# A change to a kernel

A Trainium2 kernel in Tile for eight cores. Each change is traced through the code before it is run; then its result is given, and at the end why.

## The inputs

From the reference program:

~~~python
D_MODEL = 2048
BATCH = 1
SEQ = 256
DEPTH = 2
N_MIXERS = 2
EPS = 1e-6
CONV_WIDTH = 4
SSD_EXPAND = 2
SSD_D_INNER = SSD_EXPAND * D_MODEL
SSD_HEAD_DIM = 64
SSD_HEADS = SSD_D_INNER // SSD_HEAD_DIM
SSD_GROUPS = 8
SSD_HEADS_PER_GROUP = SSD_HEADS // SSD_GROUPS
SSD_D_STATE = 128
SSD_CHUNK = 128
SSD_BC_WIDTH = SSD_GROUPS * SSD_D_STATE
SSD_CONV_DIM = SSD_D_INNER + 2 * SSD_BC_WIDTH
SSD_PROJ = SSD_D_INNER + SSD_CONV_DIM + SSD_HEADS
ML_D_INNER = 2 * D_MODEL
ML_HEADS = 8
ML_V_DIM = ML_D_INNER // ML_HEADS
ML_QK_DIM = ML_V_DIM // 2
ML_QK_WIDTH = 2 * ML_HEADS * ML_QK_DIM
ML_CHUNK = 64
ML_PROJ = ML_QK_WIDTH + 3 * ML_D_INNER + 2 * ML_HEADS
N_SSD = (DEPTH + 1) // 2
N_ML = DEPTH // 2
kernel_name = "hybrid_ssd_mlstm_adaln_trunk"
F32 = jnp.float32
~~~

The reference program's inputs, by name, type and shape, before any split over the cores:

~~~text
x: bfloat16 [1, 256, 2048]
c: bfloat16 [1, 2048]
norm_w: bfloat16 [2, 2048]
ada_w: bfloat16 [2, 2048, 6144]
ada_b: bfloat16 [2, 6144]
ssd_w_in: bfloat16 [1, 2048, 10304]
ssd_conv_w: bfloat16 [1, 4, 6144]
ssd_conv_b: bfloat16 [1, 6144]
ssd_dt_bias: bfloat16 [1, 64]
ssd_a_log: bfloat16 [1, 64]
ssd_d: bfloat16 [1, 64]
ssd_norm_w: bfloat16 [1, 4096]
ssd_w_out: bfloat16 [1, 4096, 2048]
ml_w_in: bfloat16 [1, 2048, 16400]
ml_conv_w: bfloat16 [1, 4, 4096]
ml_conv_b: bfloat16 [1, 4096]
ml_igate_b: bfloat16 [1, 8]
ml_fgate_b: bfloat16 [1, 8]
ml_norm_w: bfloat16 [1, 4096]
ml_w_out: bfloat16 [1, 4096, 2048]
final_norm_w: bfloat16 [2048]
~~~

## The kernel

This version passes the check below. Parts that the changes do not touch are left out, as marked.

~~~python
from concourse import mybir
import concourse.bass as bass
BF = mybir.dt.bfloat16
F32 = mybir.dt.float32
AF = mybir.ActivationFunctionType
ALU = mybir.AluOpType
AX = mybir.AxisListType
ALL = ("core_a", "core_b", "hbm")
GROUPS = [list(range(8))]
EPS = 1e-6
def input_shard_spec():
    return {
        "ssd_w_out": (None, ALL, None),
        "ml_w_out": (None, ALL, None),
        "ssd_norm_w": (None, ALL),
        "ml_norm_w": (None, ALL),
        "ssd_dt_bias": (None, ALL),
        "ssd_a_log": (None, ALL),
        "ssd_d": (None, ALL),
        "ml_igate_b": (None, ALL),
        "ml_fgate_b": (None, ALL),
    }
def kernel(tc, ins, outs):
    nc = tc.nc
    pe, act, dve, pool, sp = nc.tensor, nc.scalar, nc.vector, nc.gpsimd, nc.sync
    ds = bass.ds
    pid = nc.sync.partition_id()
    apid = nc.scalar.partition_id()
# ... lines 29 to 32 left out
    with stack:
        cst = stack.enter_context(tc.sbuf_pool(name="cst", bufs=1))
# ... lines 35 to 37 left out
        psY = stack.enter_context(tc.psum_pool(name="psY", bufs=1))
        psS = stack.enter_context(tc.psum_pool(name="psS", bufs=2))
        def acc_t():
            return psA.tile([128, 4, 128], F32, name="acc")
        def mm_t():
            return psM.tile([128, 512], F32, name="mm")
        def sm_t():
            return psS.tile([128, 512], F32, name="sm")
        def wchunk():
            return wp.tile([128, 16, 256], BF, name="wch")
        def t_(shape, dt, name, tag=None):
            return cst.tile(shape, dt, name=name, tag=tag or name)
        def tt(out, a, b, op):
            return dve.tensor_tensor(out=out, in0=a, in1=b, op=op)
        def sts(out, a, s, op0, b, op1):
            return dve.scalar_tensor_tensor(out=out, in0=a, scalar=s, in1=b, op0=op0, op1=op1)
        ET = mybir.EngineType
# ... lines 55 to 81 left out
        rows2 = t_([64, 128], BF, "rows2")
# ... lines 83 to 93 left out
        ab = ins["ada_b"].rearrange("l (s c) -> l s c", s=3)
        def ada_bias(l):
            act.dma_start(out=rowsE[0:6, :],
                          in_=ab[l, :, ds(apid * 256, 256)].rearrange("s (j f) -> s j f", f=128))
# ... lines 98 to 104 left out
        xv = ins["x"][0].rearrange("(t p) d -> p t d", p=128)
        sp.dma_start(out=xt[0][:], in_=xv[:, 0, :])
        ada = [ins["ada_w"][l].rearrange("(k p) c -> p k c", p=128) for l in range(2)]
        lds = []
        def load_ada(l, s, parts=4):
            w = wchunk()
            n = 16 // parts
            for h in range(parts):
                lds.append(sp.dma_start(out=w[:, n * h:n * h + n, :],
                                        in_=ada[l][:, n * h:n * h + n, ds(pid * 256 + s * 2048, 256)]))
            return w
        w_sc0 = load_ada(0, 1)
        w_sh0 = load_ada(0, 0)
        sp.dma_start(out=xt[1][:], in_=xv[:, 1, :])
        pool.dma_start(out=rows[16:32, :], in_=ins["ssd_conv_w"][0, :, ds(gpid * 512, 512)].rearrange("k (j f) -> k j f", f=128))
        cwb = ins["ssd_conv_w"][0, :, 4096:6144].rearrange("k (b c) -> b k c", b=2)
        pool.dma_start(out=rows[32:40, :], in_=cwb[:, :, ds(gpid * 128, 128)])
        pool.dma_start(out=rows[40:42, :], in_=ins["ssd_conv_b"][0, 4096:6144].rearrange("(b c) -> b c", b=2)[:, ds(gpid * 128, 128)])
        pool.dma_start(out=brow[0:1, 24:536], in_=ins["ssd_conv_b"][0:1, ds(gpid * 512, 512)])
        pool.dma_start(out=rows[42:46, :], in_=ins["ssd_norm_w"].rearrange("l (j f) -> (l j) f", f=128))
        xo = t_([32, 2048], BF, "xo", "eBB")
        for h in range(2):
            pool.dma_start(out=xo[16 * h:16 * h + 16, :], in_=ins["x"][0, ds(gpid * 16 + 128 * h, 16), :])
        def dep(inst, on, sync, reason):
            nm = lambda x: getattr(x, "ins", x)
            tc.add_manual_dep(nm(inst), nm(on).name, mybir.DependencyInfo(
                mybir.DependencyClass.Sync if sync else mybir.DependencyClass.NoSync, mybir.DependencyReason.DATA), reason=reason)
        Wi = ins["ssd_w_in"][0].rearrange("(k p) c -> p k c", p=128)
        Wm = ins["ml_w_in"][0].rearrange("(k p) c -> p k c", p=128)
        w_dt = t_([128, 16, 8], BF, "w_dt")
        sp.dma_start(out=w_dt[:], in_=Wi[:, :, ds(pid * 8 + 10240, 8)])
        def load_cols(W, off, stride):
            w = wchunk()
            for h in range(4):
                lds.append(sp.dma_start(out=w[:, 4 * h:4 * h + 4, :], in_=W[:, 4 * h:4 * h + 4, ds(pid * stride + off, 256)]))
            return w
        i0 = len(lds)
        w_x = [load_cols(Wi, 4096 + 256 * i, 512) for i in range(2)]
        ident = t_([128, 128], BF, "ident")
        dve.tensor_copy(ident[:], identf[:])
        tiny = t_([1, 2], F32, "tiny")
        def preload(f):
            act.activation(tiny[0:1, 0:1], nhalf[0:1, 0:1], f)
        cs = t_([16, 128], F32, "cs")
# ... lines 149 to 153 left out
        tt(c2[:, :, 1], ps[:, 0:16], c2[:, :, 0], ALU.subtract)
        def gemv(ps, off, w):
            for j in range(2):
                for k in range(16):
                    o = 2 * (off + j)
                    pe.matmul(ps[:, o:o + 2], w[:, k, j * 128:(j + 1) * 128], c2[:, k, :], start=(k == 0), stop=(k == 15))
        def exchange(dst, src, stream, **kw):
            with tc.collective(replica_groups=GROUPS, shared_outs=[dst], sems=1, stream=stream) as cc:
                inc = cc.remote_dma_broadcast_einops(dst, src, remote_sem=cc.sems[0], **kw)
                cc.wait_inc(cc.sems[0], inc, acquire=[dst])
                return cc.last_trigger
        def fold2(out, ps, n, bias):
            v = ps[:, 0:2 * n].rearrange("p (c two) -> p c two", two=2)
            tt(out, v[:, :, 0], bias, ALU.add)
            tt(out, out, v[:, :, 1], ALU.add)
# ... lines 169 to 174 left out
        def colscale(out, col, n=128):
            dg = t_([128, 128], F32, "dg")
            dve.tensor_scalar(out=dg[0:n, 0:n], in0=identf[0:n, 0:n], scalar1=col, scalar2=None, op0=ALU.mult)
            pe.matmul(out, onesf[0:n, :], dg[0:n, 0:n], start=True, stop=True)
        def x_square(h):
            junk = t_([128, 2048], BF, "junk", ("eAA", "eAB")[h])
            act.activation(junk[:], xt[h][:], AF.Square, accum_out=ssx[:, h:h + 1])
        def x_rstd(h):
            dve.tensor_scalar(out=ssx[:, h:h + 1], in0=ssx[:, h:h + 1], scalar1=1.0 / 2048, scalar2=EPS, op0=ALU.mult, op1=ALU.add)
            powx.append(pool.tensor_tensor(out=rx[:, h:h + 1], in0=ssx[:, h:h + 1], in1=nhalf[:], op=ALU.pow))
        def x_bc_mm(h):
            ps = sm_t()
            colscale(ps[:, 0:128], rx[:, h:h + 1])
            return ps
        def x_bcast(h):
            ps = x_bc_mm(h)
            dve.tensor_copy(rbs[h][:], ps[:, 0:128])
        def x_tr(h, kk, eng):
            ps = mm_t()
            for k2 in range(4):
                k = 4 * kk + k2
                pe.matmul(ps[:, 128 * k2:128 * k2 + 128], xt[h][:, k * 128:k * 128 + 128], ident[:], start=True, stop=True)
            v = ps[:].rearrange("p (a b) -> p a b", a=4)
            o = xTr[:, 4 * kk:4 * kk + 4, 128 * h:128 * h + 128]
            if eng is act:
                act.copy(o, v)
            else:
                dve.tensor_copy(o, v)
        def x_norm(h, kks=range(4)):
            for kk in kks:
                tt(xnT[h][kk // 2][:, 4 * (kk % 2):4 * (kk % 2) + 4, :], xTr[:, 4 * kk:4 * kk + 4, 128 * h:128 * h + 128],
                   rbs[h][:].unsqueeze(1).to_broadcast([128, 4, 128]), ALU.mult)
        x_square(0)
        x_tr(0, 0, dve)
        x_tr(0, 1, dve)
        x_rstd(0)
        x_tr(0, 2, act)
        x_tr(0, 3, act)
        m0 = t_([128, 4], F32, "m0")
        M0 = t_([128, 8, 4], F32, "M0")
        ps = sm_t()
        pe.matmul(ps[:, 0:16], rowsE[:], ident[0:16, 0:16], start=True, stop=True)
        prm = t_([128, 16], F32, "prm")
        dve.tensor_copy(prm[:], ps[:, 0:16])
        psm = sm_t()
        gemv(psm, 2, w_sc0)
        x_bcast(0)
        gemv(psm, 0, w_sh0)
        x_norm(0, [0, 1])
        fold2(m0[:], psm, 4, prm[:, 0:4])
        sts(m0[:, 2:4], m0[:, 2:4], 1.0, ALU.add, prm[:, 6:8], ALU.mult)
        trig0 = exchange(M0[:], m0[:], "m0", repeat="R p f -> S p R f")
        for p_ in powx:
            dep(trig0, p_, False, "token norms before the exchange")
        dep(lds[i0 + 2], trig0, True, "loads behind the modulation exchange")
        x_square(1)
        x_rstd(1)
        x_norm(0, [2, 3])
        for kk in range(4):
            x_tr(1, kk, act)
        prsT = t_([128, 32], F32, "prs")
        prs = prsT[:]
        hb = t_([128, 8], F32, "hb")
        hcol = t_([8, 2], F32, "hcol")
        dgx = t_([128, 4, 4, 128], BF, "dgx", "dg_c")
        def prs_make():
            ps = sm_t()
            pe.matmul(ps[:, 0:32], rows[0:64, :], ident[0:64, 16:48], start=True, stop=True)
            pe.matmul(ps[:, 32:40], onesb[0:1, :], brow[0:1, 16:24], start=True, stop=True)
            for i in range(2):
                pe.matmul(ps[0:8, 40 + i:41 + i], brow[0:1, 8 * i:8 * i + 8], onesb[0:1, 0:1], start=True, stop=True)
            dve.tensor_copy(prsT[:], ps[:, 0:32])
            dve.tensor_copy(hb[:], ps[:, 32:40])
            dve.tensor_copy(hcol[:], ps[0:8, 40:42])
        def dg_build(js, eng):
            return [eng.tensor_scalar(out=dgx[:, j, k, :], in0=ident[:], scalar1=prs[:, 4 * k + j:4 * k + j + 1], scalar2=None, op0=ALU.mult)
                    for j in js for k in range(4)]
        rb_ps = x_bc_mm(1)
        warm = psY.tile([128, 4, 128], F32, name="yps")
        def warm_up(n):
            for _ in range(n):
                pe.matmul(warm[:], ident[:], negm[:].unsqueeze(1).to_broadcast([128, 4, 128]), start=True, stop=True)
        warm_up(2)
        w_bc = wchunk()
        Wbc = Wi[:, :, 8192:10240].rearrange("p k (b c) -> p k b c", b=2)
        for hf in range(2):
            for b in range(2):
                sp.dma_start(out=w_bc[:, 8 * hf:8 * hf + 8, 128 * b:128 * b + 128], in_=Wbc[:, 8 * hf:8 * hf + 8, b, ds(pid * 128, 128)])
        w_z = [load_cols(Wi, 256 * i, 512) for i in range(2)]
        def load_wout(name):
            Wo = ins[name][0].rearrange("(k p) d -> p k d", p=128)
            res = []
            for i in range(2):
                w = wp.tile([128, 4, 1024], BF, name="wch")
                for h in range(4):
                    lds.append(sp.dma_start(out=w[:, h, :], in_=Wo[:, h, 1024 * i:1024 * i + 1024]))
                res.append(w)
            return res
        sp.dma_start(out=rows2[0:6, :], in_=ab[1, :, ds(pid * 256, 256)].rearrange("s (j f) -> s j f", f=128))
        for qk in range(2):
            sp.dma_start(out=rows2[6 + 8 * qk:14 + 8 * qk, :],
                           in_=ins["ml_conv_w"][0, :, ds(pid * 256 + 2048 * qk, 256)].rearrange("k (j f) -> k j f", f=128))
        mcb = ins["ml_conv_b"][0].rearrange("(q c) -> q c", q=2)
        sp.dma_start(out=rows2[22:26, :], in_=mcb[:, ds(pid * 256, 256)].rearrange("q (j f) -> q j f", f=128))
        sp.dma_start(out=rows2[26:30, :], in_=ins["ml_norm_w"].rearrange("l (j f) -> (l j) f", f=128))
        gbr = t_([1, 2], BF, "gbr")
        sp.dma_start(out=gbr[0:1, 0:1], in_=ins["ml_igate_b"][0:1, :])
        sp.dma_start(out=gbr[0:1, 1:2], in_=ins["ml_fgate_b"][0:1, :])
        w_o1 = load_wout("ssd_w_out")
        w_a1 = [load_ada(0, 2)] + [load_ada(1, s) for s in range(2)]
        iq = len(lds)
        w_q = load_cols(Wm, 0, 256)
        w_k = load_cols(Wm, 2048, 256)
        wgr = t_([128, 16, 16], BF, "wgr")
        sp.dma_start(out=wgr[:], in_=Wm[:, :, 16384:16400])
        w_v = [load_cols(Wm, 4096, 512)]
        iv = len(lds)
        w_v.append(load_cols(Wm, 4096 + 256, 512))
        w_og = [load_cols(Wm, 8192 + 256 * i, 512) for i in range(2)]
        iz = len(lds)
        w_mz = [load_cols(Wm, 12288 + 256 * i, 512) for i in range(2)]
        io = len(lds)
        w_o2 = load_wout("ml_w_out")
        w_g1 = load_ada(1, 2)
        fnr = t_([8, 256], BF, "fnr")
        sp.dma_start(out=fnr[:], in_=ins["final_norm_w"].rearrange("(b f) -> b f", f=256))
        Acol = t_([8, 1], F32, "Acol")
        DI = t_([128, 8, 128], BF, "DI")
        def di_make():
            for h in range(8):
                dve.tensor_scalar(out=DI[:, h, :], in0=ident[:], scalar1=hb[:, h:h + 1], scalar2=None, op0=ALU.mult)
        xres = t_([128, 16, 32], BF, "xres")
        hT = [t_([128, 16, 128], BF, "hT_%d" % h, "hT%d" % h) for h in range(2)]
        def make_h(h, engs):
            last = None
            for k in range(16):
                eng = engs[k % len(engs)]
                r, j = k // 2, k % 2
                o = hT[h][:, k, :]
                if eng is act:
                    act.activation(o, xnT[h][k // 8][:, k % 8, :], AF.Identity, scale=M0[:, r, 2 + j:3 + j], bias=M0[:, r, j:j + 1])
                else:
                    x_ = eng.tensor_scalar(out=o, in0=xnT[h][k // 8][:, k % 8, :], scalar1=M0[:, r, 2 + j:3 + j],
                                           scalar2=M0[:, r, j:j + 1], op0=ALU.mult, op1=ALU.add)
                    if eng is pool:
                        last = x_
            return last
        aW = t_([128, 16, 8], F32, "aW", "sqo")
        sh2 = t_([128, 16, 2], BF, "sh2")
        tt(aW[:].rearrange("p (r j) c -> p r j c", j=2), w_dt[:].rearrange("p (r j) c -> p r j c", j=2),
           M0[:, :, 2:4].unsqueeze(3).to_broadcast([128, 8, 2, 8]), ALU.mult)
        HE = [dve, act, dve, act, dve, dve, act, dve, pool, act, dve, pool, dve, act, dve, pool]
        ph = make_h(0, HE)
        dve.tensor_copy(rbs[1][:], rb_ps[:, 0:128])
        dve.tensor_copy(aWb[:, :, 0:8], aW[:])
        tt(aWb[:, :, 32:40], aW[:], aWb[:, :, 0:8], ALU.subtract)
        dve.tensor_copy(sh2[:, :, 0].rearrange("p (r j) -> p r j", j=2), M0[:, :, 0:2])
        tt(sh2[:, :, 1].rearrange("p (r j) -> p r j", j=2), M0[:, :, 0:2], sh2[:, :, 0].rearrange("p (r j) -> p r j", j=2), ALU.subtract)
        preload(AF.Softplus)
        def dt_mm():
            psd = sm_t()
            psc = sm_t()
            for k in range(16):
                pe.matmul(psd[0:40, 0:256], aWb[:, k, :], xTr[:, k, :], start=(k == 0), stop=(k == 15))
            for k in range(16):
                pe.matmul(psc[0:8, 0:2], w_dt[:, k, :], sh2[:, k, :], start=(k == 0), stop=(k == 15))
            return psd, psc
        dtc = t_([8, 1], F32, "dtc")
        dlo = t_([8, 256], F32, "dlo", "rsum")
        dtr = t_([8, 256], F32, "dtr", "cvb")
        avr = t_([8, 256], F32, "avr", "x1_0")
        acs = t_([8, 256], F32, "acs", "x1_1")
        dts = t_([128, 2, 8], F32, "dts")
        amid = t_([8, 256], BF, "amid")
        ares = t_([8, 2, 256], F32, "ares", "cvq")
        na3 = t_([72, 256], BF, "na3", "xb")
        def proj(w, h_of):
            ps = acc_t()
            for j in range(2):
                for k in range(16):
                    pe.matmul(ps[:, j, :], w[:, k, 128 * j:128 * j + 128], h_of(k), start=(k == 0), stop=(k == 15))
            return ps[:, 0:2, :]
        def h1(h):
            return lambda k: hT[h][:, k, :]
# ... lines 359 to 365 left out
        BLK = {"AA": (0, 0), "AB": (0, 1), "BB": (1, 1)}
        def dt_rest(psd, psc):
            act.copy(dlo[:], psd[32:40, 0:256])
            tt(dtc[:], psc[0:8, 0:1], hcol[:, 0:1], ALU.add)
            tt(dtc[:], psc[0:8, 1:2], dtc[:], ALU.add)
            tt(dlo[:], psd[0:8, 0:256], dlo[:], ALU.add)
            for t in range(2):
                tt(dlo[:, 128 * t:128 * t + 128], dlo[:, 128 * t:128 * t + 128], rbs[t][0:8, :], ALU.mult)
            act.activation(dtr[:], dlo[:], AF.Softplus, bias=dtc[:])
            act.activation(Acol[:], hcol[:, 1:2], AF.Exp)
        def av_make():
            dve.tensor_scalar(out=avr[:], in0=dtr[:], scalar1=Acol[:], scalar2=-1.0, op0=ALU.mult, op1=ALU.mult)
            dve.tensor_tensor_scan(out=acs[:], data0=ones8[:], data1=avr[:], initial=0.0, op0=ALU.mult, op1=ALU.add)
            dve.tensor_copy(a3[0:8, :], acs[:])
            tt(ares[:, 0, :], acs[:], a3[0:8, :], ALU.subtract)
            dve.tensor_copy(amid[:], ares[:, 0, :])
            dve.tensor_copy(a3[32:40, :], ares[:, 0, :])
            tt(ares[:, 1, :], ares[:, 0, :], amid[:], ALU.subtract)
            dve.tensor_copy(a3[64:72, :], ares[:, 1, :])
            dve.tensor_scalar(out=na3[:], in0=a3[:], scalar1=-1.0, scalar2=None, op0=ALU.mult)
        def dts_make():
            ps = sm_t()
            for t in range(2):
                pe.matmul(ps[:, 8 * t:8 * t + 8], dtr[:, 128 * t:128 * t + 128], identf[0:8, 0:8], start=True, stop=True)
            dve.tensor_copy(dts[:], ps[:, 0:16].rearrange("p (t h) -> p t h", t=2))
        def e_blk(nm):
            sb, tb = BLK[nm]
            E_ = t_([128, 8, 128], F32, "E" + nm, "e" + nm)
            for q in range(2):
                ps = mm_t()
                v = ps[:].rearrange("p (a b) -> p a b", a=4)
                pe.matmul(v, na3[:, 128 * sb:128 * sb + 128], i3[:, 4 * q:4 * q + 4].unsqueeze(2).to_broadcast([72, 4, 128]),
                          start=True, stop=False, skip_group_check=True)
                for i in range(4):
                    h = 4 * q + i
                    pe.matmul(v[:, i, :], i3[:, h:h + 1].to_broadcast([72, 128]), a3[:, 128 * tb:128 * tb + 128],
                              start=False, stop=(i == 3 and sb != tb), skip_group_check=True)
                if sb == tb:
                    pe.matmul(v, ident[:], negm[:].unsqueeze(1).to_broadcast([128, 4, 128]),
                              start=False, stop=True, skip_group_check=True)
                act.activation(E_[:, 4 * q:4 * q + 4, :], v, AF.Exp)
            Ed[nm] = E_
        def xres_make():
            ps = mm_t()
            for k in range(16):
                pe.matmul(ps[:, 32 * k:32 * k + 32], xo[:, 128 * k:128 * k + 128], ident[0:32, 0:32], start=True, stop=True)
            act.copy(xres[:].rearrange("p a b -> p (a b)"), ps[:])
        def rms_col(pcol, extra=None):
            col = t_([128, 1], F32, "rcol")
            if extra is None:
                dve.tensor_scalar(out=col[:], in0=pcol, scalar1=1.0 / 512, scalar2=EPS, op0=ALU.mult, op1=ALU.add)
            else:
                sts(col[:], pcol, 1.0 / 512, ALU.mult, extra, ALU.add)
            pool.tensor_tensor(out=col[:], in0=col[:], in1=nhalf[:], op=ALU.pow)
            return col
        def conv(out, src, t0, w, b):
            dve.tensor_scalar(out=out[0], in0=src[0][:, t0:t0 + 128], scalar1=w[0][0], scalar2=b[0], op0=ALU.mult, op1=ALU.add)
            dve.tensor_scalar(out=out[1], in0=src[1][:, t0:t0 + 128], scalar1=w[1][0], scalar2=b[1], op0=ALU.mult, op1=ALU.add)
            for k in range(1, 4):
                for i in range(2):
                    sts(out[i], src[i][:, t0 + k:t0 + k + 128], w[i][k], ALU.mult, out[i], ALU.add)
        def s_x(i, h):
            ps = proj(w_x[i], h1(h))
            act.copy(xpre[:, 2 * i:2 * i + 2, 3 + 128 * h:131 + 128 * h], ps)
        def s_xconv(h):
            t0 = 128 * h
            pc = mm_t()
            pe.matmul(pc[:], onesb[0:1, :], brow[0:1, 24:536], start=True, stop=False, skip_group_check=True)
            for j in range(4):
                for k in range(4):
                    pe.matmul(pc[:, 128 * j:128 * j + 128], xpre[:, j, t0 + k:t0 + k + 128], dgx[:, j, k, :],
                              start=False, stop=(j == 3 and k == 3), skip_group_check=True)
            act.activation(xs[:, h, :], pc[:], AF.Silu)
        def s_xdt(h):
            tt(xdt[:, h, :].rearrange("p (h c) -> p h c", h=8), xs[:, h, :].rearrange("p (h c) -> p h c", h=8),
               dts[:, h, :].unsqueeze(2).to_broadcast([128, 8, 64]), ALU.mult)
        def s_bc(h):
            t0 = 128 * h
            ps = proj(w_bc, h1(h))
            act.copy(xpre[:, 4:6, 3 + t0:131 + t0], ps)
        def s_bcconv(h):
            t0 = 128 * h
            cv = t_([128, 2, 128], F32, "cvb")
            conv([cv[:, b, :] for b in range(2)], [xpre[:, 4 + b] for b in range(2)], t0,
                 [[prs[:, 16 + 4 * b + k:17 + 4 * b + k] for k in range(4)] for b in range(2)], [prs[:, 24 + b:25 + b] for b in range(2)])
            act.activation(bc[:, :, t0:t0 + 128], cv[:], AF.Silu)
        def s_cb(h, only=None):
            t0 = 128 * h
            for nm in ([only] if only else ["AA"] if h == 0 else ["AB", "BB"]):
                sb = BLK[nm][0]
                pc = mm_t()
                pe.matmul(pc[:, 0:128], bc[:, 0, 128 * sb:128 * sb + 128], bc[:, 1, t0:t0 + 128], start=True, stop=True)
                cb = t_([128, 128], F32, "cb" + nm)
                dve.tensor_copy(cb[:], pc[:, 0:128])
                M = t_([128, 8, 128], BF, "M" + nm)
                for q in range(2):
                    tt(M[:, 4 * q:4 * q + 4, :], Ed[nm][:, 4 * q:4 * q + 4, :], cb[:].unsqueeze(1).to_broadcast([128, 4, 128]), ALU.mult)
                Md[nm] = M
        st = {}
        def s_y(h):
            yps = psY.tile([128, 4, 128], F32, name="yps")
# ... lines 467 to 478 left out
        def s_z(i, h):
            if i == 0:
                st["sz%d" % h] = t_([128, 4, 128], F32, "sz%d" % h, ("sz", "n10")[h])
            act.activation(st["sz%d" % h][:, 2 * i:2 * i + 2, :], proj(w_z[i], h1(h)), AF.Silu)
        def s_gate(i, h):
            if i == 0:
                st["sq"] = t_([128, 4, 128], BF, "sq")
                st["pss"] = sm_t()
            sz, sq, pss, yps = st["sz%d" % h], st["sq"], st["pss"], st["y"]
            s = slice(2 * i, 2 * i + 2)
            tt(sz[:, s, :], yps[:, s, :], sz[:, s, :], ALU.mult)
            act.activation(sq[:, s, :], sz[:, s, :], AF.Square)
            tt(gTs[h][:, s, :], sz[:, s, :], prs[:, 26 + 2 * i:28 + 2 * i].unsqueeze(2).to_broadcast([128, 2, 128]), ALU.mult)
        def s_ss(i):
            for j in range(2 * i, 2 * i + 2):
                pe.matmul(st["pss"][:, 0:1], st["sq"][:, j, :], onesb[:, 0:1], start=(j == 0), stop=(j == 3))
        def fscale(extra=None):
            return fscale2(rms_col(st["pss"][:, 0:1], extra))
        def fscale2(col):
            dg = t_([128, 128], F32, "dg")
            dve.tensor_scalar(out=dg[:], in0=identf[:], scalar1=col[:], scalar2=None, op0=ALU.mult)
            return dg
        def fbcast(fb, dg):
            pb = sm_t()
            pe.matmul(pb[:, 0:128], onesf[:], dg[:], start=True, stop=True)
            dve.tensor_copy(fb[:], pb[:, 0:128])
        obfs = {}
        def o_mm(w_o, y, kk):
            ps = acc_t()
            for k2 in range(4):
                k = 4 * kk + k2
                w = w_o[k // 8]
                c = (k % 8) * 128
                for j in range(4):
                    pe.matmul(ps[:, k2, :], w[:, j, c:c + 128], y[:, j, :], start=(j == 0), stop=(j == 3))
            return ps
        def o_ev(ps, fb, kk):
            if kk == 0:
                st["obf"] = t_([128, 8, 16, 16], BF, "obf", "n00")
            tt(st["obf"][:, :, 4 * kk:4 * kk + 4, :].rearrange("p s k t -> p k s t"),
               ps[:].rearrange("p k (s t) -> p k s t", s=8),
               fb[:].rearrange("p (s t) -> p s t", s=8).unsqueeze(1).to_broadcast([128, 4, 8, 16]), ALU.mult)
        def o_send(tag):
            rcv = t_([128, 8, 256], BF, "rcv", "n01")
            st["trig"] = exchange(rcv[:], st["obf"][:].rearrange("p s k t -> p s (k t)"), tag, rearrange="R p S f -> S p R f")
            return rcv
        def o_sum(rcv, tag, on_pe):
            if not on_pe:
                sm = t_([128, 256], F32, "psum_" + tag, "rsum")
                dve.tensor_reduce(out=sm[:], in_=rcv[:].rearrange("p r f -> p f r"), axis=AX.X, op=ALU.add)
                return sm[:]
            ps = mm_t()
            for r in range(8):
                pe.matmul(ps[:, 0:256], ident[:], rcv[:, r, :], start=(r == 0), stop=(r == 7))
            return ps[:, 0:256]
        mg = t_([128, 2], F32, "mg")
        MG = t_([128, 8, 2], F32, "MG")
# ... lines 536 to 542 left out
        def v4(ap):
            return ap.rearrange("p (r j) t -> p r j t", r=8)
        def v3(ap):
            return ap.rearrange("p a b -> p (a b)")
        def mf(M):
            return M.unsqueeze(3).to_broadcast([128, 8, 2, 16])
        def prm2_make():
            ps = sm_t()
            pe.matmul(ps[:, 0:32], rows2[:], ident[0:64, 0:32], start=True, stop=True)
            p2 = t_([128, 32], F32, "prm2")
            dve.tensor_copy(p2[:], ps[:, 0:32])
            return p2
        def mod_gate0():
            ps = sm_t()
            gemv(ps, 0, w_a1[0])
            fold2(mg[:], ps, 2, prm[:, 4:6])
            exchange(MG[:], mg[:], "mg", repeat="R p f -> S p R f")
        def mod_1(i):
            if i == 0:
                st["pm"] = sm_t()
            gemv(st["pm"], 2 * i, w_a1[1 + i])
            if i == 1:
                fold2(m1[:], st["pm"], 4, prm2[:, 0:4])
                sts(m1[:, 2:4], m1[:, 2:4], 1.0, ALU.add, prm[:, 8:10], ALU.mult)
                exchange(M1[:], m1[:], "m1", repeat="R p f -> S p R f")
        def b_x1(h, P1):
            X = x1[h]
            tt(v4(X[:]), P1.rearrange("p (r j t) -> p r j t", r=8, j=2), mf(MG[:]), ALU.mult)
            tt(X[:], X[:], xres[:, :, 16 * h:16 * h + 16], ALU.add)
            sqo = t_([128, 16, 16], BF, "sqo")
            act.activation(sqo[:], X[:], AF.Square)
            st["sqo"] = sqo
        def b_ss():
            pss = sm_t()
            for k in range(16):
                pe.matmul(pss[0:16, 0:1], st["sqo"][:, k, :], onesb[:, 0:1], start=(k == 0), stop=(k == 15))
            col = t_([16, 1], F32, "col16")
            dve.tensor_scalar(out=col[:], in0=pss[0:16, 0:1], scalar1=1.0 / 2048, scalar2=EPS, op0=ALU.mult, op1=ALU.add)
            pool.tensor_tensor(out=col[:], in0=col[:], in1=nhalf[0:16, :], op=ALU.pow)
            st["col"] = col
        def b_h2(h):
            xa = t_([128, 16, 16], F32, "xa")
            pb = sm_t()
            colscale(pb[:, 0:16], st["col"][:], 16)
            tt(xa[:], x1[h][:], pb[:, 0:16].unsqueeze(1).to_broadcast([128, 16, 16]), ALU.mult)
            hown = t_([128, 16, 16], BF, "hown")
            tt(v4(xa[:]), v4(xa[:]), mf(M1[:, :, 2:4]), ALU.mult)
            tt(v4(hown[:]), v4(xa[:]), mf(M1[:, :, 0:2]), ALU.add)
            return exchange(hT2[:, h], v3(hown[:]), "h2%d" % h, repeat="R p f -> S p R f")
        def b_nat(h, engs):
            for k in range(0, 16, 2):
                eng = engs[k // 2 % len(engs)]
                (eng.copy if eng is act else eng.tensor_copy)(
                    hT2n[:, k:k + 2, 128 * h:128 * h + 128].rearrange("p k (r t) -> p k r t", r=8),
                    hT2[:, h, :, 16 * k:16 * k + 32].rearrange("p r (k t) -> p k r t", k=2))
        s_x(0, 0)
        prs_make()
        for i_ in dg_build([0, 1, 2, 3], pool):
            dep(i_, ph, False, "h first")
        psd, psc = dt_mm()
        x_norm(1)
        dt_rest(psd, psc)
        make_h(1, [dve, act, dve, dve, act, dve, dve, act])
        s_x(1, 0)
        xres_make()
        av_make()
        for b in range(3):
            dve.tensor_copy(i3[32 * b:32 * b + 8, :], ident[32 * b:32 * b + 8, 32 * b:32 * b + 8])
        sel8 = t_([8, 8, 16], BF, "sel8")
        dve.tensor_copy(sel8[:], ident[0:8, 0:8].unsqueeze(2).to_broadcast([8, 8, 16]))
        s_x(0, 1)
        e_blk("AA")
        s_x(1, 1)
        e_blk("AB")
        s_bc(0)
        e_blk("BB")
        preload(AF.Silu)
        s_bcconv(0)
        dts_make()
        s_xconv(0)
        s_xdt(0)
        di_make()
        s_bc(1)
        s_xconv(1)
        s_bcconv(1)
        s_z(0, 0)
        s_cb(0)
        s_xdt(1)
        s_z(1, 0)
        s_y(0)
        s_gate(0, 0)
        s_gate(1, 0)
        s_z(0, 1)
        s_ss(0)
        s_ss(1)
        col = rms_col(st["pss"][:, 0:1])
        s_cb(1, "AB")
        dg = fscale2(col)
        p0 = o_mm(w_o1, gTs[0], 0)
        fbcast(fbs[0], dg)
        o_ev(p0, fbs[0], 0)
        for kk in range(1, 4):
            p0 = o_mm(w_o1, gTs[0], kk)
            o_ev(p0, fbs[0], kk)
        rcvA = o_send("x1a")
        dep(lds[iv], st["trig"], True, "loads behind the exchange")
        s_cb(1, "BB")
        prm2 = prm2_make()
        mod_gate0()
        s_z(1, 1)
        s_y(1)
        s_gate(0, 1)
        s_gate(1, 1)
        mod_1(0)
        mod_1(1)
        s_ss(0)
        s_ss(1)
        dg = fscale()
        P1A = o_sum(rcvA, "x1a", True)
        b_x1(0, P1A)
        p0 = o_mm(w_o1, gTs[1], 0)
        fbcast(fbs[1], dg)
        o_ev(p0, fbs[1], 0)
        p0 = o_mm(w_o1, gTs[1], 1)
        b_ss()
        o_ev(p0, fbs[1], 1)
        p0 = o_mm(w_o1, gTs[1], 2)
        tg = b_h2(0)
        dep(lds[iz], tg, True, "loads behind the exchange")
        o_ev(p0, fbs[1], 2)
        p0 = o_mm(w_o1, gTs[1], 3)
        o_ev(p0, fbs[1], 3)
        rcvB = o_send("x1b")
        wg = t_([128, 16, 2], BF, "wg")
        for i in range(2):
            dve.tensor_copy(wg[:, :, i:i + 1], wgr[:, :, ds(vpid + 8 * i, 1)])
        gb = t_([128, 2], F32, "gb")
        ps = sm_t()
        pe.matmul(ps[:, 0:2], onesb[0:1, :], gbr[0:1, :], start=True, stop=True)
        dve.tensor_copy(gb[:], ps[:, 0:2])
        dve.tensor_scalar(out=gb[:, 1:2], in0=gb[:, 1:2], scalar1=-1.0, scalar2=None, op0=ALU.mult)
        gcol = t_([128, 2, 2], F32, "gcol")
        uc = t_([128, 2], F32, "uc")
        MtA = t_([1, 2, 128], F32, "MtA")
        nMt = t_([1, 2, 128], F32, "nMt")
        nFM = t_([1, 2, 128], F32, "nFM")
        EE = {nm: t_([128, 128], F32, "EE" + nm) for nm in BLK}
        PP = {nm: t_([128, 128], BF, "PP" + nm) for nm in BLK}
# ... lines 691 to 695 left out
        vb = t_([128, 2, 512], BF, "vb", "MAB")
        yTs = [t_([128, 4, 128], BF, "yT%d" % h, "gT%d" % h) for h in range(2)]
        fb2 = [t_([128, 128], F32, "fbm%d" % h, "fb%d" % h) for h in range(2)]
        def h2(h):
            return lambda k: hT2[:, h, :, 16 * k:16 * k + 16]
        def nms(h):
            return ["AA"] if h == 0 else ["AB", "BB"]
        def m_qk(i, h):
            t0 = 128 * h
            ps = proj((w_q, w_k)[i], h2(h))
            act.copy(qpre[:, 2 * i:2 * i + 2, 3 + t0:131 + t0], ps)
        def m_gates(h):
            t0 = 128 * h
            pg = sm_t()
            for k in range(16):
                pe.matmul(pg[:, 0:2], hT2n[:, k, t0:t0 + 128], wg[:, k, :], start=(k == 0), stop=(k == 15))
            dve.tensor_scalar(out=gcol[:, h, 0:1], in0=pg[:, 0:1], scalar1=gb[:, 0:1], scalar2=None, op0=ALU.add)
            act.activation(gcol[:, h, 1:2], pg[:, 1:2], AF.Softplus, scale=-1.0, bias=gb[:, 1:2])
        def m_scan(h):
            pr = sm_t()
            pe.matmul(pr[0:1, 0:128], gcol[:, h, 1:2], tri[:, 0:128], start=True, stop=False)
            if h:
                pe.matmul(pr[0:1, 0:128], gcol[:, 0, 1:2], onesf[:], start=False, stop=False)
            pe.matmul(pr[0:1, 0:128], gcol[:, h, 0:1], identf[:], start=False, stop=True)
            pe.matmul(pr[0:1, 128:256], gcol[:, h, 1:2], tri[:, 0:128], start=True, stop=(h == 0))
            if h:
                pe.matmul(pr[0:1, 128:256], gcol[:, 0, 1:2], onesf[:], start=False, stop=True)
            pe.matmul(pr[:, 256:257], tri[:, 0:128], gcol[:, h, 1:2], start=True, stop=False)
            if h:
                pe.matmul(pr[:, 256:257], onesf[:], gcol[:, 0, 1:2], start=False, stop=False)
            pe.matmul(pr[:, 256:257], identf[:], gcol[:, h, 0:1], start=False, stop=True)
            dve.tensor_tensor_scan(out=MtA[:, h, :], data0=zeror[:], data1=pr[0:1, 0:128],
                                   initial=(0.0 if h == 0 else MtA[:, 0, 127:128]), op0=ALU.max, op1=ALU.max)
            dve.tensor_copy(uc[:, h:h + 1], pr[:, 256:257])
            dve.tensor_scalar(out=nMt[:, h, :], in0=MtA[:, h, :], scalar1=-1.0, scalar2=None, op0=ALU.mult)
            tt(nFM[:, h, :], pr[0:1, 128:256], MtA[:, h, :], ALU.subtract)
        def m_E(h):
            pE = sm_t()
            for i, nm in enumerate(nms(h)):
                diag = BLK[nm][0] == BLK[nm][1]
                o = pE[:, 128 * i:128 * i + 128]
                pe.matmul(o, onesf[0:1, :], nMt[:, h, :], start=True, stop=not diag, skip_group_check=True)
                if diag:
                    pe.matmul(o, ident[:], negm[:], start=False, stop=True, skip_group_check=True)
            pe.matmul(pE[:, 256:257], nFM[:, h, :], onesf[0:1, 0:1], start=True, stop=True)
            for i, nm in enumerate(nms(h)):
                act.activation(EE[nm][:], pE[:, 128 * i:128 * i + 128], AF.Exp, bias=uc[:, BLK[nm][0]:BLK[nm][0] + 1])
            act.activation(em[:, h:h + 1], pE[:, 256:257], AF.Exp)
        def m_conv(h, ii):
            t0 = 128 * h
            if ii[0] == 0:
                st["cv"] = t_([128, 4, 128], F32, "cvq")
            col = lambda i, k: prm2[:, 6 + 8 * (i // 2) + 2 * k + i % 2:7 + 8 * (i // 2) + 2 * k + i % 2]
            conv([st["cv"][:, i, :] for i in ii], [qpre[:, i] for i in ii], t0,
                 [[col(i, k) for k in range(4)] for i in ii], [prm2[:, 22 + i:23 + i] for i in ii])
        def m_silu(h):
            t0 = 128 * h
            act.activation(qkT[:, :, t0:t0 + 128], st["cv"][:], AF.Silu)
        def m_S(h):
            t0 = 128 * h
            pS = mm_t()
            for i, nm in enumerate(nms(h)):
                sb = BLK[nm][0]
                for j in range(2):
                    pe.matmul(pS[:, 128 * i:128 * i + 128], qkT[:, 2 + j, 128 * sb:128 * sb + 128], qkT[:, j, t0:t0 + 128],
                              start=(j == 0), stop=(j == 1))
            for i, nm in enumerate(nms(h)):
                sts(PP[nm][:], pS[:, 128 * i:128 * i + 128], 1.0 / 16, ALU.mult, EE[nm][:], ALU.mult)
        def m_v(i, h):
            t0 = 128 * h
            ps = acc_t()
            for k in range(16):
                pe.matmul(ps[:, 0:2, :].rearrange("p a b -> p (a b)"), hT2n[:, k, t0:t0 + 128], w_v[i][:, k, :], start=(k == 0), stop=(k == 15))
            act.mul(vb[:, h, 256 * i:256 * i + 256], ps[:, 0:2, :].rearrange("p a b -> p (a b)"), 0.5)
        def m_num(h):
# ... lines 771 to 774 left out
            nps = psY.tile([128, 4, 128], F32, name="yps")
# ... lines 776 to 785 left out
        def m_om(i, h):
            if i == 0:
                st["og"] = t_([128, 4, 128], F32, "og", "sz")
            act.activation(st["og"][:, 2 * i:2 * i + 2, :], proj(w_og[i], h2(h)), AF.Tanh, scale=0.5)
        def m_o(i, h):
            if i == 0:
                st["gn%d" % h] = t_([128, 4, 128], F32, "gn%d" % h, ("MBB", "eAB")[h])
                st["sq"] = t_([128, 4, 128], BF, "sq")
                st["pss"] = sm_t()
            og, gn, sq = st["og"], st["gn%d" % h], st["sq"]
            s = slice(2 * i, 2 * i + 2)
            sts(v3(og[:, s, :]), v3(og[:, s, :]), 1.0, ALU.add, v3(st["n"][:, s, :]), ALU.mult)
            act.activation(sq[:, s, :], og[:, s, :], AF.Square)
            tt(gn[:, s, :], og[:, s, :], prm2[:, 26 + 2 * i:28 + 2 * i].unsqueeze(2).to_broadcast([128, 2, 128]), ALU.mult)
        def m_z(i, h):
            if i == 0:
                st["szm"] = t_([128, 4, 128], F32, "szm", "eAA")
            s = slice(2 * i, 2 * i + 2)
            ps = proj(w_mz[i], h2(h))
            act.activation(st["szm"][:, s, :], ps, AF.Silu)
            tt(yTs[h][:, s, :], st["gn%d" % h][:, s, :], st["szm"][:, s, :], ALU.mult)
        def mod_2():
            ps = sm_t()
            gemv(ps, 0, w_g1)
            fold2(m2[:], ps, 2, prm2[:, 4:6])
            exchange(M2[:], m2[:], "m2", repeat="R p f -> S p R f")
        fin = [t_([128, 8, 256], BF, "fin%d" % h, "n1%d" % h) for h in range(2)]
        ov = outs[0][0].rearrange("(h r t) (b d) -> h b t r d", h=2, t=16, b=8)
        fnw = t_([128, 256], BF, "fnw")
        def f_x2(h, P2):
            X = t_([128, 16, 16], F32, "x2", "eBB")
            tt(v4(X[:]), P2.rearrange("p (r j t) -> p r j t", r=8, j=2), mf(M2[:]), ALU.mult)
            tt(X[:], X[:], x1[h][:], ALU.add)
            sqf = t_([128, 16, 16], F32, "sqf")
            act.activation(sqf[:], X[:], AF.Square)
            xb = t_([128, 4, 2, 2, 16], BF, "xb")
            st["xb"] = xb
            for q in range(4):
                (act.copy if h == 0 or q % 2 == 0 else dve.tensor_copy)(xb[:, q].rearrange("p f k t -> p k f t"), X[:, 4 * q:4 * q + 4, :].rearrange("p (k f) t -> p k f t", k=2))
            ss = t_([128, 16], F32, "ss")
            dve.tensor_reduce(out=ss[:], in_=sqf[:].rearrange("p k t -> p t k"), axis=AX.X, op=ALU.add)
            ss8 = t_([128, 8, 16], F32, "ss8")
            st["ss8"] = ss8
            dve.tensor_copy(ss8[:], ss[:].unsqueeze(1).to_broadcast([128, 8, 16]))
        def f_mm():
            xb = st["xb"]
            pf = mm_t()
            for q in range(4):
                for f in range(2):
                    pe.matmul(pf[32 * q:32 * q + 32, 128 * f:128 * f + 128], xb[:, q, f].rearrange("p k t -> p (k t)"), ident[:], start=True, stop=True)
            pss = sm_t()
            pe.matmul(pss[:, 0:1], st["ss8"][:].rearrange("p a b -> p (a b)"), onesf[:, 0:1], start=True, stop=True)
            r2 = t_([128, 1], F32, "r2")
            dve.tensor_scalar(out=r2[:], in0=pss[:, 0:1], scalar1=1.0 / 2048, scalar2=EPS, op0=ALU.mult, op1=ALU.add)
            pool.tensor_tensor(out=r2[:], in0=r2[:], in1=nhalf[:], op=ALU.pow)
            fo = t_([128, 256], BF, "fo")
            st["fo"] = fo
            sts(fo[:], pf[:, 0:256], r2[:], ALU.mult, fnw[:], ALU.mult)
        def f_send(h):
            exchange(fin[h][:], st["fo"][:], "fin%d" % h, repeat="R p f -> S p R f")
        def f_out(h):
            for b in range(8):
                (sp if b % 2 == 0 else act).dma_start(out=ov[h, b], in_=fin[h][16 * b:16 * b + 16, :, :])
        P1B = o_sum(rcvB, "x1b", True)
        b_x1(1, P1B)
        b_nat(0, [dve, act, dve, pool])
        preload(AF.Softplus)
        m_qk(0, 0)
        b_ss()
        m_qk(1, 0)
        tg = b_h2(1)
        dep(lds[io], tg, True, "loads behind the exchange")
        m_gates(0)
        preload(AF.Exp)
        m_conv(0, [0, 1])
        m_om(0, 0)
        m_conv(0, [2, 3])
        m_scan(0)
        m_om(1, 0)
        m_E(0)
        preload(AF.Silu)
        m_silu(0)
        m_v(0, 0)
        m_v(1, 0)
        b_nat(1, [pool])
        m_S(0)
        m_qk(0, 1)
        m_num(0)
        m_o(0, 0)
        m_o(1, 0)
        preload(AF.Softplus)
        m_qk(1, 1)
        m_gates(1)
        s_ss(0)
        s_ss(1)
        col = rms_col(st["pss"][:, 0:1], mx[:, 0, 1:2])
        m_conv(1, [0, 1])
        dgA = fscale2(col)
        m_z(0, 0)
        m_scan(1)
        fbcast(fb2[0], dgA)
        m_z(1, 0)
        preload(AF.Exp)
        m_E(1)
        m_conv(1, [2, 3])
        preload(AF.Silu)
        m_silu(1)
        m_v(0, 1)
        m_v(1, 1)
        m_S(1)
        m_om(0, 1)
        m_num(1)
        m_om(1, 1)
        m_o(0, 1)
        m_o(1, 1)
        mod_2()
        for kk in range(4):
            p0 = o_mm(w_o2, yTs[0], kk)
            o_ev(p0, fb2[0], kk)
        rcvA = o_send("x2a")
        s_ss(0)
        s_ss(1)
        dgB = fscale(mx[:, 1, 1:2])
        m_z(0, 1)
        ps = sm_t()
        pe.matmul(ps[:, 0:256], sel8[:].rearrange("p a b -> p (a b)"), fnr[:], start=True, stop=True)
        dve.tensor_copy(fnw[:], ps[:, 0:256])
        fbcast(fb2[1], dgB)
        m_z(1, 1)
        p0 = o_mm(w_o2, yTs[1], 0)
        o_ev(p0, fb2[1], 0)
        P2 = o_sum(rcvA, "x2a", True)
        f_x2(0, P2)
        p0 = o_mm(w_o2, yTs[1], 1)
        o_ev(p0, fb2[1], 1)
        p0 = o_mm(w_o2, yTs[1], 2)
        o_ev(p0, fb2[1], 2)
        f_mm()
        f_send(0)
        p0 = o_mm(w_o2, yTs[1], 3)
        o_ev(p0, fb2[1], 3)
        rcvB = o_send("x2b")
        f_out(0)
        P2 = o_sum(rcvB, "x2b", True)
        f_x2(1, P2)
        f_mm()
        f_send(1)
        f_out(1)
~~~

## The check

Each version is built for the chip and then run in the instruction-level simulator with its race detector on. The run must end, and the outputs must be finite and agree with the reference within bounds. A version can fail by a data race, a semaphore race, a deadlock, NaN or inf, wrong values, a read of memory that it has not written, or a refusal by the build. The simulator fills memory that was never written with NaN and refuses most reads of bytes that still belong to an earlier tile. Tile gives a tile its slot at its first write; tiles of one tag take their slots in the order in which the code first writes them, while other ready work may be reordered; a deadlock over slots is found when the kernel is built.

## Change 1, to the kernel above

~~~diff
--- before.py
+++ after.py
@@ -218,11 +218,11 @@
         dve.tensor_copy(prm[:], ps[:, 0:16])
         psm = sm_t()
         gemv(psm, 2, w_sc0)
+        gemv(psm, 0, w_sh0)
         x_bcast(0)
-        gemv(psm, 0, w_sh0)
-        x_norm(0, [0, 1])
         fold2(m0[:], psm, 4, prm[:, 0:4])
         sts(m0[:, 2:4], m0[:, 2:4], 1.0, ALU.add, prm[:, 6:8], ALU.mult)
+        x_norm(0, [0, 1])
         trig0 = exchange(M0[:], m0[:], "m0", repeat="R p f -> S p R f")
         for p_ in powx:
             dep(trig0, p_, False, "token norms before the exchange")
@@ -250,8 +250,8 @@
             return [eng.tensor_scalar(out=dgx[:, j, k, :], in0=ident[:], scalar1=prs[:, 4 * k + j:4 * k + j + 1], scalar2=None, op0=ALU.mult)
                     for j in js for k in range(4)]
         rb_ps = x_bc_mm(1)
-        warm = psY.tile([128, 4, 128], F32, name="yps")
         def warm_up(n):
+            warm = psY.tile([128, 4, 128], F32, name="yps")
             for _ in range(n):
                 pe.matmul(warm[:], ident[:], negm[:].unsqueeze(1).to_broadcast([128, 4, 128]), start=True, stop=True)
         warm_up(2)
@@ -270,16 +270,6 @@
                     lds.append(sp.dma_start(out=w[:, h, :], in_=Wo[:, h, 1024 * i:1024 * i + 1024]))
                 res.append(w)
             return res
-        sp.dma_start(out=rows2[0:6, :], in_=ab[1, :, ds(pid * 256, 256)].rearrange("s (j f) -> s j f", f=128))
-        for qk in range(2):
-            sp.dma_start(out=rows2[6 + 8 * qk:14 + 8 * qk, :],
-                           in_=ins["ml_conv_w"][0, :, ds(pid * 256 + 2048 * qk, 256)].rearrange("k (j f) -> k j f", f=128))
-        mcb = ins["ml_conv_b"][0].rearrange("(q c) -> q c", q=2)
-        sp.dma_start(out=rows2[22:26, :], in_=mcb[:, ds(pid * 256, 256)].rearrange("q (j f) -> q j f", f=128))
-        sp.dma_start(out=rows2[26:30, :], in_=ins["ml_norm_w"].rearrange("l (j f) -> (l j) f", f=128))
-        gbr = t_([1, 2], BF, "gbr")
-        sp.dma_start(out=gbr[0:1, 0:1], in_=ins["ml_igate_b"][0:1, :])
-        sp.dma_start(out=gbr[0:1, 1:2], in_=ins["ml_fgate_b"][0:1, :])
         w_o1 = load_wout("ssd_w_out")
         w_a1 = [load_ada(0, 2)] + [load_ada(1, s) for s in range(2)]
         iq = len(lds)
@@ -331,6 +321,16 @@
         dve.tensor_copy(sh2[:, :, 0].rearrange("p (r j) -> p r j", j=2), M0[:, :, 0:2])
         tt(sh2[:, :, 1].rearrange("p (r j) -> p r j", j=2), M0[:, :, 0:2], sh2[:, :, 0].rearrange("p (r j) -> p r j", j=2), ALU.subtract)
         preload(AF.Softplus)
+        act.dma_start(out=rows2[0:6, :], in_=ab[1, :, ds(apid * 256, 256)].rearrange("s (j f) -> s j f", f=128))
+        for qk in range(2):
+            act.dma_start(out=rows2[6 + 8 * qk:14 + 8 * qk, :],
+                           in_=ins["ml_conv_w"][0, :, ds(apid * 256 + 2048 * qk, 256)].rearrange("k (j f) -> k j f", f=128))
+        mcb = ins["ml_conv_b"][0].rearrange("(q c) -> q c", q=2)
+        act.dma_start(out=rows2[22:26, :], in_=mcb[:, ds(apid * 256, 256)].rearrange("q (j f) -> q j f", f=128))
+        act.dma_start(out=rows2[26:30, :], in_=ins["ml_norm_w"].rearrange("l (j f) -> (l j) f", f=128))
+        gbr = t_([1, 2], BF, "gbr")
+        act.dma_start(out=gbr[0:1, 0:1], in_=ins["ml_igate_b"][0:1, :])
+        act.dma_start(out=gbr[0:1, 1:2], in_=ins["ml_fgate_b"][0:1, :])
         def dt_mm():
             psd = sm_t()
             psc = sm_t()
@@ -596,25 +596,26 @@
                     hT2n[:, k:k + 2, 128 * h:128 * h + 128].rearrange("p k (r t) -> p k r t", r=8),
                     hT2[:, h, :, 16 * k:16 * k + 32].rearrange("p r (k t) -> p k r t", k=2))
         s_x(0, 0)
+        x_norm(1)
+        make_h(1, [dve, act, dve, act, dve, dve, act, dve])
+        s_x(1, 0)
         prs_make()
         for i_ in dg_build([0, 1, 2, 3], pool):
             dep(i_, ph, False, "h first")
         psd, psc = dt_mm()
-        x_norm(1)
+        s_x(0, 1)
         dt_rest(psd, psc)
-        make_h(1, [dve, act, dve, dve, act, dve, dve, act])
-        s_x(1, 0)
         xres_make()
         av_make()
         for b in range(3):
             dve.tensor_copy(i3[32 * b:32 * b + 8, :], ident[32 * b:32 * b + 8, 32 * b:32 * b + 8])
-        sel8 = t_([8, 8, 16], BF, "sel8")
-        dve.tensor_copy(sel8[:], ident[0:8, 0:8].unsqueeze(2).to_broadcast([8, 8, 16]))
-        s_x(0, 1)
+        sel8 = t_([8, 16, 8], BF, "sel8")
+        dve.tensor_copy(sel8[:], ident[0:8, 0:8].unsqueeze(1).to_broadcast([8, 16, 8]))
+        s_x(1, 1)
+        s_bc(0)
         e_blk("AA")
-        s_x(1, 1)
+        s_bc(1)
         e_blk("AB")
-        s_bc(0)
         e_blk("BB")
         preload(AF.Silu)
         s_bcconv(0)
@@ -622,7 +623,6 @@
         s_xconv(0)
         s_xdt(0)
         di_make()
-        s_bc(1)
         s_xconv(1)
         s_bcconv(1)
         s_z(0, 0)
@@ -645,7 +645,7 @@
             p0 = o_mm(w_o1, gTs[0], kk)
             o_ev(p0, fbs[0], kk)
         rcvA = o_send("x1a")
-        dep(lds[iv], st["trig"], True, "loads behind the exchange")
+        dep(lds[iv - 3], st["trig"], True, "loads behind the exchange")
         s_cb(1, "BB")
         prm2 = prm2_make()
         mod_gate0()
@@ -668,7 +668,7 @@
         o_ev(p0, fbs[1], 1)
         p0 = o_mm(w_o1, gTs[1], 2)
         tg = b_h2(0)
-        dep(lds[iz], tg, True, "loads behind the exchange")
+        dep(lds[iz - 4], tg, True, "loads behind the exchange")
         o_ev(p0, fbs[1], 2)
         p0 = o_mm(w_o1, gTs[1], 3)
         o_ev(p0, fbs[1], 3)
@@ -810,7 +810,7 @@
             fold2(m2[:], ps, 2, prm2[:, 4:6])
             exchange(M2[:], m2[:], "m2", repeat="R p f -> S p R f")
         fin = [t_([128, 8, 256], BF, "fin%d" % h, "n1%d" % h) for h in range(2)]
-        ov = outs[0][0].rearrange("(h r t) (b d) -> h b t r d", h=2, t=16, b=8)
+        ov = outs[0][0].rearrange("(h r t) (b d) -> h (t b) r d", h=2, t=16, b=8)
         fnw = t_([128, 256], BF, "fnw")
         def f_x2(h, P2):
             X = t_([128, 16, 16], F32, "x2", "eBB")
@@ -818,21 +818,21 @@
             tt(X[:], X[:], x1[h][:], ALU.add)
             sqf = t_([128, 16, 16], F32, "sqf")
             act.activation(sqf[:], X[:], AF.Square)
-            xb = t_([128, 4, 2, 2, 16], BF, "xb")
+            xb = t_([128, 2, 16, 8], BF, "xb")
             st["xb"] = xb
-            for q in range(4):
-                (act.copy if h == 0 or q % 2 == 0 else dve.tensor_copy)(xb[:, q].rearrange("p f k t -> p k f t"), X[:, 4 * q:4 * q + 4, :].rearrange("p (k f) t -> p k f t", k=2))
+            for f in range(2):
+                (act.copy if f == 0 else dve.tensor_copy)(xb[:, f].rearrange("p t b -> p b t"),
+                                                          X[:].rearrange("p (b f) t -> p f b t", f=2)[:, f])
             ss = t_([128, 16], F32, "ss")
             dve.tensor_reduce(out=ss[:], in_=sqf[:].rearrange("p k t -> p t k"), axis=AX.X, op=ALU.add)
-            ss8 = t_([128, 8, 16], F32, "ss8")
+            ss8 = t_([128, 16, 8], F32, "ss8")
             st["ss8"] = ss8
-            dve.tensor_copy(ss8[:], ss[:].unsqueeze(1).to_broadcast([128, 8, 16]))
+            dve.tensor_copy(ss8[:], ss[:].unsqueeze(2).to_broadcast([128, 16, 8]))
         def f_mm():
             xb = st["xb"]
             pf = mm_t()
-            for q in range(4):
-                for f in range(2):
-                    pe.matmul(pf[32 * q:32 * q + 32, 128 * f:128 * f + 128], xb[:, q, f].rearrange("p k t -> p (k t)"), ident[:], start=True, stop=True)
+            for f in range(2):
+                pe.matmul(pf[:, 128 * f:128 * f + 128], xb[:, f].rearrange("p t b -> p (t b)"), ident[:], start=True, stop=True)
             pss = sm_t()
             pe.matmul(pss[:, 0:1], st["ss8"][:].rearrange("p a b -> p (a b)"), onesf[:, 0:1], start=True, stop=True)
             r2 = t_([128, 1], F32, "r2")
@@ -844,20 +844,21 @@
         def f_send(h):
             exchange(fin[h][:], st["fo"][:], "fin%d" % h, repeat="R p f -> S p R f")
         def f_out(h):
-            for b in range(8):
-                (sp if b % 2 == 0 else act).dma_start(out=ov[h, b], in_=fin[h][16 * b:16 * b + 16, :, :])
+            for i in range(2):
+                (sp, act)[i].dma_start(out=ov[h, :, 4 * i:4 * i + 4, :], in_=fin[h][:, 4 * i:4 * i + 4, :])
+        preload(AF.Softplus)
+        warm_up(5)
+        b_nat(0, [dve, act, dve, pool])
+        m_qk(0, 0)
         P1B = o_sum(rcvB, "x1b", True)
         b_x1(1, P1B)
-        b_nat(0, [dve, act, dve, pool])
-        preload(AF.Softplus)
-        m_qk(0, 0)
+        m_conv(0, [0, 1])
+        m_qk(1, 0)
         b_ss()
-        m_qk(1, 0)
+        m_gates(0)
+        preload(AF.Exp)
         tg = b_h2(1)
         dep(lds[io], tg, True, "loads behind the exchange")
-        m_gates(0)
-        preload(AF.Exp)
-        m_conv(0, [0, 1])
         m_om(0, 0)
         m_conv(0, [2, 3])
         m_scan(0)
@@ -911,20 +912,18 @@
         pe.matmul(ps[:, 0:256], sel8[:].rearrange("p a b -> p (a b)"), fnr[:], start=True, stop=True)
         dve.tensor_copy(fnw[:], ps[:, 0:256])
         fbcast(fb2[1], dgB)
+        P2 = o_sum(rcvA, "x2a", True)
         m_z(1, 1)
+        f_x2(0, P2)
         p0 = o_mm(w_o2, yTs[1], 0)
         o_ev(p0, fb2[1], 0)
-        P2 = o_sum(rcvA, "x2a", True)
-        f_x2(0, P2)
-        p0 = o_mm(w_o2, yTs[1], 1)
-        o_ev(p0, fb2[1], 1)
-        p0 = o_mm(w_o2, yTs[1], 2)
-        o_ev(p0, fb2[1], 2)
         f_mm()
         f_send(0)
-        p0 = o_mm(w_o2, yTs[1], 3)
-        o_ev(p0, fb2[1], 3)
+        for kk in range(1, 4):
+            p0 = o_mm(w_o2, yTs[1], kk)
+            o_ev(p0, fb2[1], kk)
         rcvB = o_send("x2b")
+        warm_up(9)
         f_out(0)
         P2 = o_sum(rcvB, "x2b", True)
         f_x2(1, P2)
~~~

### Trace

1. Hunks in order.
- Head: `gemv(psm, 0, w_sh0)` goes before `x_bcast(0)`, and `x_norm(0, [0, 1])` goes after the `sts` on `m0`. Touches psS slots, `rbs[0]`, `xnT[0]`.
- `warm` is now allocated inside `warm_up` (psY, one slot).
- `rows2` and `gbr` loads move from `sp`/`pid` to `act`/`apid`, after the first `preload(AF.Softplus)`.
- `x_norm(1)`, `make_h(1)`, `s_x(1,0)` move before `prs_make`/`dt_mm`; `s_x(0,1)`, `s_x(1,1)`, `s_bc(0)`, `s_bc(1)` move up; `sel8` becomes [8,16,8].
- Load dependencies shift to `lds[iv - 3]` and `lds[iz - 4]`.
- Final layout changes from (b t) to (t b): `ov`, `xb`, `ss8`, `f_mm`, `f_out`.
- mLSTM head reordered, with `warm_up(5)` added.
- Tail: `P2`, `f_x2(0)`, `f_mm`, `f_send(0)` move earlier; `warm_up(9)` added.

2. Head. psS has two slots. First writes in order: the `prm` tile, then `psm`, then the tile of `x_bcast(0)`. The third needs the `prm` slot, whose only reader is `dve.tensor_copy(prm[:], ps[:, 0:16])`, earlier. `fold2` frees `psm` afterwards and needs no third slot. Both 16-step groups of `gemv` in `psm` run one after another, each completing before the next `start`. On the PSUM page of the Trainium skill a start clears bits and not data, so the finished columns stay. `x_norm(0,[0,1])` still follows `rbs[0]` and precedes `make_h(0)`.

3. psY. Does a tile per `warm_up` call collide with `yps` or `nps` in the single slot? Call one: two matmuls, no reader, released before `s_y(0)`. Call two, n=5: the previous tile is that of `s_y(1)`, last read by `s_gate(1, 1)`, which is earlier in the code; `m_num(0)` comes after. Call three, n=9: the previous tile is `nps` of `m_num(1)`, whose `st["n"]` is last read by `m_o(1, 1)`, also earlier. `m_num` and `s_y` are partly left out; the printed readers all precede. Output is 4*128 fp32 = 2 KiB, one bank, and each matmul is `start=True, stop=True`. `ident` and `negm` are already operands of `m_E`, and no printed tile written after `m_E(1)` takes a tag named for them.

4. `rows2`. Writers now: rows 0:6, 6:14, 14:22, 22:26, 26:30, the same rows as before. Reader: `pe.matmul(ps[:, 0:32], rows2[:], ident[0:64, 0:32]...)` in `prm2_make`, called far later, after `o_send("x1a")`. Rows 30 to 63 are not written by either version of these lines; their writer is in the left-out part and the change does not alter it. Is the register right for the queue? `apid = nc.scalar.partition_id()` belongs to the scalar engine, and `ada_bias` already uses it on `act`. Every expression was switched to `apid`. `gbr` is bound before `gb` uses it. The loads are plain same-type copies, which the DMA page allows on the ACT queue.

5. Middle reorder. `x_norm(1)` needs `rbs[1]` and `xTr` for h=1. `dve.tensor_copy(rbs[1][:], rb_ps[:, 0:128])` sits after `make_h(0)`, outside the moved code, and `x_tr(1, kk, act)` is earlier. `make_h(1)` reads `xnT[1]` and `M0`, both ready. `prs_make` precedes `dt_rest` (uses `hcol`), `dg_build` (uses `prs`) and `di_make` (uses `hb`). psS order: `rb_ps`, the `prs_make` tile, `psd`, `psc`. `psd` and `psc` hold both slots while `s_x(0, 1)` runs, but that uses only `acc_t`. `dt_rest` frees both before `dts_make` asks for one.

6. `s_bc(1)` early: it writes `xpre[:, 4:6, 131:259]`. `s_bcconv(0)` reads columns k to k+127 for k = 0..3, highest 130. Disjoint. `s_bcconv(1)` with t0=128 reads 128 to 258, all written. The `cvb` tag holds `dtr`, then `cv`; `dts_make`, though coded after `s_bcconv(0)`, must read `dtr` before `cv` is written. Its matmuls need only `dtr`, `identf` and a psS slot, none of which waits on the conv, and they are on PE, the conv on DVE. So no circle, and this pair keeps its order.

7. Dependencies. `iv` is taken after the four loads of `w_v[0]`, so `lds[iv - 3]` is its second part. `iz` follows eight `w_og` loads, so `lds[iz - 4]` is the first part of `w_og[1]`. Could either trigger need a load queued behind it? The x1a exchange needs `w_x`, `w_bc`, `w_z`, `w_o1`, all queued earlier. The `h20` trigger needs also `w_a1`, earlier. `m_v` and `m_om` come after. The removed `sp` loads of `rows2` no longer share that queue, so `prm2` cannot be caught behind the wait. Splitting a chunk is harmless: Tile orders the reader after all four parts.

8. mLSTM head. `b_nat(0)` reads `hT2[:, 0]` after exchange h20. `m_qk(0, 0)` writes `qpre[:, 0:2]`; `m_conv(0, [0, 1])` reads exactly i = 0, 1 and allocates `st["cv"]` in `cvq`, whose earlier `ares` is finished. `m_conv(0,[2,3])` follows `m_qk(1, 0)`. `b_ss` reads the `sqo` of `b_x1(1)`, and `st["col"]` is untouched by `m_gates` before `b_h2(1)`. `m_gates(0)` reads `hT2n`, `wg`, `gb`, written above it. psS sequence: `pss`, `pg`, `pb`, each read soon after. The tags of `hT2n` and `qpre` are in left-out lines; any earlier tile there would need a reader newly behind them, and the printed operands of `b_x1(1)` that they overtake are `rcvB`, `MG`, `xres`, `x1[1]`, which show other tags where printed.

9. Layout. In `X`, k = 2b+f. `X[:].rearrange("p (b f) t -> p f b t", f=2)[:, f]` is [128,8,16]; the destination `xb[:, f]` as "p b t" is [128,8,16]. Size stays 256 bf16, so the tag `xb` is unchanged. The matmul with `lhsT` of 128 columns (t b) and `ident` gives partition m = 8t+b, column 128f+p, so model column 256b+128f+p. Test m = 13: t=1, b=5. `ss8` [128,16,8] flattens to ss[t=1] at column 13. `sel8` column 13 selects row 13 mod 8 = 5 of `fnr`. All three agree. m=127 gives t=15, b=7, also consistent.

10. Output. `ov` merges (t b): t stride 2048, b stride 256 with b=8, and 8*256 = 2048, so the merge is one uniform step. `ov[h, :, 4i:4i+4, :]` is [128,4,256], matching `fin[h][:, 4i:4i+4, :]`. i = 0 and 1 cover r = 0..7; rows 128h+16r+t are each written once. Partitions come from dim 0 only, as the SBUF page requires.

11. Tail. `P2` takes a psM slot and is read by `f_x2(0)`; `m_z(1, 1)` and `o_mm` use psA. `f_mm` waits only on `f_x2(0)`. The exchange order stays x2a, fin0, x2b, fin1. `rcvB` reuses tag `n01` after `o_sum(rcvA)` has been coded. `x2` in `eBB` does not touch `szm` (`eAA`) or `gn1` (`eAB`). `dgB` is consumed by `fbcast(fb2[1], dgB)` before any other `dg`.

12. Weighing. No printed line shows a fault. Riskiest new access is the (t b) permutation, where one stale member would give wrong values; `sel8`, `ss8`, `xb` and `ov` all changed together, closed by `"(h r t) (b d) -> h (t b) r d"`. Second is a slot circle through left-out tags. The forecast is that the version will pass.

Verdict before the run: it passes the check (chance of passing: 88 in 100).

### Result

The version passed the check.

## Why change 1 passed

A near version deadlocked:

~~~text
concourse.bass_interp.DeadlockException: Deadlock detected!
Tile rcv_1537 (needed by I-1539, InstRemoteDMABroadcastHostgenTriggerAnt from kernel.py::161) is waiting for a slot of tag 'n01' of pool 'cst' (bufs=1); all of that tag's slots are held by rcv_1208.
Tile yps_1056 (needed by I-1057, InstMatmult from kernel.py::473) is waiting for a slot of tag 'yps' (without tag= or offset=, a tile's tag is its name) of pool 'psY' (bufs=1); all of that tag's slots are held by yps_370.
If the tiles on a line above must be live at the same time, raise bufs= for their tag or give some of them another tag.
[cut]
~~~

From that version to this one (the hunks that bear on the fault; 4 others are left out):

~~~diff
--- before.py
+++ after.py
@@ -251,6 +251,6 @@
                     for j in js for k in range(4)]
         rb_ps = x_bc_mm(1)
-        warm = psY.tile([128, 4, 128], F32, name="yps")
         def warm_up(n):
+            warm = psY.tile([128, 4, 128], F32, name="yps")
             for _ in range(n):
                 pe.matmul(warm[:], ident[:], negm[:].unsqueeze(1).to_broadcast([128, 4, 128]), start=True, stop=True)
~~~

The easiest break was the single `psY` slot, tag `yps`, which `s_y`, `m_num` and the warm-up matmuls share. The change adds `warm_up(5)` between `s_y(1)` and `m_num(0)`, and `warm_up(9)` after `m_num(1)`. The line that keeps it right is `warm = psY.tile([128, 4, 128], F32, name="yps")` inside `warm_up`. Each call gets its own tile, released after that call's matmuls. Calls and users then take turns: `warm_up(2)`, `s_y(0)`, `s_y(1)`, `warm_up(5)`, `m_num(0)`, `m_num(1)`, `warm_up(9)`.

The near version allocated `warm` once, outside. That tile's last writer was then `warm_up(9)`, so it stayed live across `s_y` and `m_num`. The message names this: `yps_1056`, needed by the matmul I-1057, waits for the slot held by `yps_370`, evidently that `warm`. Its release needs the matmuls of `warm_up(5)` and `warm_up(9)`, which are coded behind I-1057 on the same engine. The message shows the slot still held, so Tile did not bring them forward, and the wait is circular. The other line, `rcv_1537` waiting on `n01` held by `rcv_1208`, is likely a consequence; the message is cut.

The deciding rule, that a slot is freed only after all the tile's accesses, is how Tile releases a tile; the message shows only which tile held the slot. The passing kernel also allocated `warm` outside, but only `warm_up(2)` used it, before `s_y(0)`, and that protected it.

The trace in hindsight. The forecast was right. Step 3 decided it: it took the three calls in turn, each with the previous tile's last reader (`s_gate(1, 1)`, `m_o(1, 1)`) coded earlier, and the near version's deadlock is over that very slot. Two steps are loose, without effect on the result. Step 2 speaks of both groups of `gemv` in `psm`, but two calls of two columns each make four groups of 16 matmuls, which still run one after another. Step 11 says that `f_mm` waits only on `f_x2(0)`, but it also reads `fnw`, whose copy is coded earlier. Recounted: `iv - 3` is the second part of `w_v[0]`, `iz - 4` the first of `w_og[1]`; column 13 gives t=1, b=5; `s_bcconv(0)` reads up to 130. Steps 3, 4 and 8 leaned on left-out lines (`s_y`, `m_num`, the remaining rows of `rows2`, the tags of `hT2n` and `qpre`). The pass settles those doubts for the build and the simulator; a chip is not run. Step 12 ranked the (t b) permutation first and a slot circle through left-out tags second; the near version broke over a printed tag, `yps`.

To carry over. When a helper that writes a pool tile gains later calls, check where the tile is allocated: with bufs=1, one tile shared by all calls stays live to the last call and blocks every other tile of its tag between them.
